# A change to a kernel

A Trainium2 kernel in Tile. Each change is traced through the code before it is run; then its result is given, and at the end why.

## The inputs

From the reference program:

~~~python
D_MODEL = 1024
BATCH = 1
SEQ = 1024
DEPTH = 1
PLE_DIM = 256
HEAD_DIM = 64
ATTN_WIDTH = D_MODEL // 2
ATTN_HEADS = ATTN_WIDTH // HEAD_DIM
SSM_WIDTH = D_MODEL - ATTN_WIDTH
SSM_GROUP = 16
SSM_GROUPS = SSM_WIDTH // SSM_GROUP
SSM_STATE = 64
MIX_WIDTH = ATTN_WIDTH + SSM_WIDTH
IN_WIDTH = 4 * ATTN_WIDTH + 2 * SSM_WIDTH
DILATED_CONFIGS = ((128, 1), (512, 4), (2048, 16))
BLOCK_Q = 128
EPS = 1e-6
DT_MIN = 1e-3
DT_MAX = 1e-1
kernel_name = "hymba_s5_longnet_hybrid"
_drawn_inputs = setup_inputs
def setup_inputs(seed: int = 0) -> dict:
    key = jax.random.key(seed)
    ks = jax.random.split(key, 24)
    f32 = jnp.float32
    nrm = lambda k, shape, scale: jax.random.normal(k, shape, f32) * scale
    x = nrm(ks[0], (BATCH, SEQ, D_MODEL), 1.0)
    p = nrm(ks[1], (DEPTH, BATCH, SEQ, PLE_DIM), 1.0)
    mix_norm = 1.0 + nrm(ks[2], (DEPTH, D_MODEL), 0.02)
    w_in = nrm(ks[3], (DEPTH, D_MODEL, IN_WIDTH), D_MODEL ** -0.5)
    q_norm = 1.0 + nrm(ks[4], (DEPTH, HEAD_DIM), 0.02)
    k_norm = 1.0 + nrm(ks[5], (DEPTH, HEAD_DIM), 0.02)
    n_idx = jnp.arange(SSM_STATE, dtype=f32)
    lambda_re = -0.5 + nrm(ks[6], (DEPTH, SSM_GROUPS, SSM_STATE), 0.01)
    lambda_im = math.pi * n_idx + nrm(ks[7], (DEPTH, SSM_GROUPS, SSM_STATE), 0.01)
    log_dt = jax.random.uniform(ks[8], (DEPTH, SSM_GROUPS), f32, math.log(DT_MIN), math.log(DT_MAX))
    b_re = nrm(ks[9], (DEPTH, SSM_GROUPS, SSM_STATE, SSM_GROUP), (2.0 * SSM_GROUP) ** -0.5)
    b_im = nrm(ks[10], (DEPTH, SSM_GROUPS, SSM_STATE, SSM_GROUP), (2.0 * SSM_GROUP) ** -0.5)
    c_re = nrm(ks[11], (DEPTH, SSM_GROUPS, SSM_GROUP, SSM_STATE), (2.0 * SSM_STATE) ** -0.5)
    c_im = nrm(ks[12], (DEPTH, SSM_GROUPS, SSM_GROUP, SSM_STATE), (2.0 * SSM_STATE) ** -0.5)
    d_skip = nrm(ks[13], (DEPTH, SSM_WIDTH), 1.0)
    w_glu = nrm(ks[14], (DEPTH, SSM_WIDTH, SSM_WIDTH), SSM_WIDTH ** -0.5)
    b_glu = nrm(ks[15], (DEPTH, SSM_WIDTH), 0.02)
    w_out = nrm(ks[16], (DEPTH, MIX_WIDTH, D_MODEL), MIX_WIDTH ** -0.5)
    ple_norm = 1.0 + nrm(ks[17], (DEPTH, D_MODEL), 0.02)
    w_ple_gate = nrm(ks[18], (DEPTH, D_MODEL, D_MODEL), D_MODEL ** -0.5)
    w_ple_proj = nrm(ks[19], (DEPTH, PLE_DIM, D_MODEL), PLE_DIM ** -0.5)
    return {"x": x, "p": p, "mix_norm": mix_norm, "w_in": w_in, "q_norm": q_norm,
            "k_norm": k_norm, "lambda_re": lambda_re, "lambda_im": lambda_im, "log_dt": log_dt,
            "b_re": b_re, "b_im": b_im, "c_re": c_re, "c_im": c_im, "d_skip": d_skip,
            "w_glu": w_glu, "b_glu": b_glu, "w_out": w_out, "ple_norm": ple_norm,
            "w_ple_gate": w_ple_gate, "w_ple_proj": w_ple_proj}
def setup_inputs(seed=0):
    import zlib
    import numpy as np
    out = dict(_drawn_inputs(seed))
    spreads = {}
    factors = {'mix_norm': 8.0,
     'q_norm': 8.0,
     'k_norm': 8.0,
     'lambda_re': 64.0,
     'lambda_im': 60.088,
     'log_dt': 60.4,
     'b_re': 64.0,
     'b_im': 64.0,
     'c_re': 64.0,
     'c_im': 64.0,
     'b_glu': 39.639,
     'ple_norm': 64.0,
     'p': 2.9,
     'w_ple_gate': 4.34,
     'w_ple_proj': 2.901}
    for name, (base, spread) in spreads.items():
        noise = np.random.default_rng([zlib.crc32(name.encode()), seed]).standard_normal(out[name].shape)
        drawn = base * np.exp(spread * noise) if base else spread * noise
        out[name] = __import__('jax').numpy.asarray(drawn.astype(out[name].dtype))
    for name, factor in factors.items():
        out[name] = (out[name] * factor).astype(out[name].dtype)
    return out
~~~

## The kernel

This version passes the check below. Parts that the changes do not touch are left out, as marked.

~~~python
import math
from contextlib import ExitStack
import numpy as np
import concourse.bass as bass
import concourse.tile as tile
from concourse import mybir
from concourse._compat import with_exitstack
F32 = mybir.dt.float32
F32R = mybir.dt.float32r
F16 = mybir.dt.float16
I32 = mybir.dt.int32
AF = mybir.ActivationFunctionType
OP = mybir.AluOpType
AX = mybir.AxisListType
BANKS = {"big": 2, "s": 3, "t": 2, "pv": 1}
PSUM = bass.MemoryType.PSUM
DRAM = bass.MemoryType.DRAM
AHEAD = 3000
WARM = 5
DT = 2
WQ = 1
XA = 1
MX = "S"
GL = "QV"
UE = "QV"
SB2 = "QQQQQQQV"
GA = 1
GB = ("big", "s", "big", "s")
LASTC = ((0, 512), (512, 768), (768, 1024))
YP = (1000, 1000)
SE = "VVVVVQVV"
XC = 512
RAW = (3, 2)
LE = "QQQQQQQQ"
HE = "VVVVVVVV"
EY = "QVQVQVQV"
LG = "QV"
LO = {"s": "QV", "a": "QV"}
LP = {"s": 3000, "a": 3000}
EM = "VVVV"
EG = "QQQQ"
EA = "QQ"
ATT = 100
GS = (1, 1, 1, 1, 1, 0, 0, 0)
VS = (1, 1, 1, 1, 1, 1, 1, 1)
VB = ("big", "big", "t", "big", "big", "big", "big", "big")
QB = ("big", "s", "big", "s")
VG = ((0, 1), (2,), (3,), (4,), (5,), (6,), (7,))
OS = (2,) * 8 + (3,) * 8
PB = {"prb": (2, 2), "hl": (2, 2), "pt": (3, 2)}
SB = (2, 1, 1, 1, 4, 4, 4, 6)
P = 128
S = 1024
D = 1024
KT = 8
NB = 8
H = 8
G = 32
EPS = 1e-6
MAGIC = 12582912.0
PIO2 = (1.5703125, 4.837512969970703125e-4, 7.54978995489188216e-8)
LN2 = (0.693359375, -2.12194440e-4)
EXPC = (1.9875691500e-4, 1.3981999507e-3, 8.3334519073e-3, 4.1665795894e-2, 1.6666665459e-1, 5.0000001201e-1)
SINC = (-1.9515295891e-4, 8.3321608736e-3, -1.6666654611e-1)
COSC = (2.443315711809948e-5, -1.388731625493765e-3, 4.166664568298827e-2)
@with_exitstack
def hybrid_layer(ctx: ExitStack, tc: tile.TileContext, a: dict, dbg=None):
    nc = tc.nc
    V, A, Q, T = nc.vector, nc.scalar, nc.gpsimd, nc.tensor
    E = {"Q": Q, "V": V}
    cp = ctx.enter_context(tc.tile_pool(name="cp", bufs=1))
    ps = ctx.enter_context(tc.tile_pool(name="ps", bufs=2, space=PSUM))
    dr = ctx.enter_context(tc.tile_pool(name="dr", bufs=1, space=DRAM))
    def bank(tag, name, shape=(P, 512)):
        return ps.tile(list(shape), F32, tag=tag, name=name, bufs=BANKS[tag])
    def const(name, shape, src):
        t = cp.tile(list(shape), F32, name=name)
        nc.sync.dma_start(t, src)
        return t
    def bcast_rows(ap, n):
        return ap.unsqueeze(0).to_broadcast([P, n])
    u_s = dr.tile([4, 8, P, P], F32, name="u_s")
    k_s = dr.tile([512, 240], F32, name="k_s")
    sg_s = dr.tile([512, S], F32, name="sg_s")
    sa_s = dr.tile([512, S], F32, name="sa_s")
    yg_s = dr.tile([512, S], F32, name="yg_s")
    h_s = dr.tile([D, S], F32, name="h_s")
    def mm3(o, lh, ll, rh, rl, first, last):
        T.matmul(o, lh, rh, start=first, stop=False)
        T.matmul(o, lh, rl, start=False, stop=False)
        T.matmul(o, ll, rh, start=False, stop=last)
    def rsqrt(pool, v, shape, tag, steps=3):
        y = pool.tile(list(shape), I32, tag=tag + "y", name=tag + "y")
        t = pool.tile(list(shape), F32, tag=tag + "t", name=tag + "t")
        V.tensor_scalar(y, v.bitcast(I32), 1, None, op0=OP.logical_shift_right)
        V.tensor_scalar(y, y, -1.0, float(0x5F3759DF), op0=OP.mult, op1=OP.add)
        f = y.bitcast(F32)
        for _ in range(steps):
            V.tensor_tensor(t, f, f, op=OP.mult)
            V.scalar_tensor_tensor(t, t, -0.5, v, op0=OP.mult, op1=OP.mult)
            V.scalar_tensor_tensor(f, t, 1.5, f, op0=OP.add, op1=OP.mult)
        return f
    ident = cp.tile([P, P], F32, name="ident")
    wp = ctx.enter_context(tc.tile_pool(name="wp", bufs=4, side="right"))
    rp = ctx.enter_context(tc.tile_pool(name="rp", bufs=2, side="right"))
    ph1 = ExitStack()
    rawp = [ph1.enter_context(tc.tile_pool(name="raw1", bufs=RAW[0], side="right"))]
    xp = ph1.enter_context(tc.tile_pool(name="xp", bufs=1, side="right"))
    mixn = xp.tile([P, KT], F32, name="mixn")
    MQ = {"Q": Q, "A": A, "S": nc.sync}
    ones = cp.tile([P, 1], F32, name="ones")
    warm = cp.tile([P, 1], F32, name="warm")
    with tc.high_priority(offset=2 * AHEAD):
        V.memset(ones, 1.0)
        A.activation(warm, ones, AF.Square)
        MQ[MX].dma_start(mixn, a["mix_norm"])
        wt_ = bank("t", "warm", (P, 256))
        for _ in range(WARM):
            T.matmul(wt_, ones.to_broadcast([P, P]), ones.to_broadcast([P, 256]), start=True, stop=True)
    sp = ExitStack()
    s1 = sp.enter_context(tc.tile_pool(name="s1", bufs=1))
    wbp = sp.enter_context(tc.tile_pool(name="wbp", bufs=2))
    def load_w(pool, src, k, c0, tagp="w", gain=None, nbuf=8, norm=None, lo="QV", pri=AHEAD):
        with tc.high_priority(offset=pri):
            return load_w_(pool, src, k, c0, tagp, gain, nbuf, norm, lo)
    def load_w_(pool, src, k, c0, tagp, gain, nbuf, norm, lo_on):
        raw = rawp[0].tile([P, 512], F32, tag="wr", name=f"{tagp}r{k}_{c0}")
        nc.sync.dma_start(raw, src[k * P:(k + 1) * P, c0:c0 + 512])
        th, tl = ("pg", "pg") if tagp == "pg" else (tagp + "h", tagp + "l")
        hi = pool.tile([P, 512], F32R, tag=th, name=f"{tagp}h{k}_{c0}", bufs=nbuf)
        lo = pool.tile([P, 512], F32R, tag=tl, name=f"{tagp}l{k}_{c0}", bufs=nbuf)
        if norm is not None:
            A.activation(ev(f"fro{k}"), raw, AF.Square, scale=mixn[:, k:k + 1], accum_out=norm)
        if gain is None:
            A.activation(hi, raw, AF.Copy)
            E[lo_on[k % len(lo_on)]].tensor_tensor(lo, raw, hi.bitcast(F32), op=OP.subtract)
        else:
            A.activation(hi, raw, AF.Copy, scale=gain)
            V.scalar_tensor_tensor(lo, raw, gain, hi.bitcast(F32), op0=OP.mult, op1=OP.subtract)
        return hi, lo
    xh = [xp.tile([P, S], F32R, name=f"xh{k}") for k in range(KT)]
    xl = [xp.tile([P, S], F32R, name=f"xl{k}") for k in range(KT)]
    rrp = ExitStack()
    rr = rrp.enter_context(tc.tile_pool(name="rr", bufs=1, side="right"))
    rrow = rr.tile([P, S], F32, name="rrow")
    xrp = ExitStack()
    xq = xrp.enter_context(tc.tile_pool(name="xq", bufs=1, side="right"))
    ss = xq.tile([P, S], F32, name="ss")
    col = cp.tile([P, 3 * NB], F32, name="col")
    rcol, rsq_, vcol = col[:, 0:NB], col[:, NB:2 * NB], col[:, 2 * NB:3 * NB]
    def stats(ss, name, out_col, out_row):
        t = bank("t", name + "c", (P, NB))
        for b in range(NB):
            T.matmul(t[:, b:b + 1], ss[:, b * P:(b + 1) * P], ones, start=True, stop=True)
        V.tensor_scalar(vcol, t, 1.0 / D, EPS, op0=OP.mult, op1=OP.add)
        r = rsqrt(cp, vcol, [P, NB], "rs")
        V.tensor_copy(out_col, r)
        for n in range(2):
# ... lines 159 to 165 left out
    for k in range(KT):
        xr = xq.tile([P, S], F32, tag="xr", name=f"xr{k}", bufs=4)
        with tc.high_priority(offset=AHEAD):
            nc.sync.dma_start(xr[:, 0:XC], a["x"][k * P:(k + 1) * P, 0:XC])
        wu.append(load_w(wp, a["w_in"], k, 2048))
        if XC < S:
            with tc.high_priority(offset=AHEAD):
                nc.sync.dma_start(xr[:, XC:], a["x"][k * P:(k + 1) * P, XC:])
        if k == 0:
            nc.sync.dma_start(ident, a["ident"])
        for n in range(2):
            c = slice(n * 512, (n + 1) * 512)
            with tc.high_priority(offset=AHEAD if k < XA else 0):
                A.activation(xh[k][:, c], xr[:, c], AF.Copy, scale=mixn[:, k:k + 1])
                V.scalar_tensor_tensor(xl[k][:, c], xr[:, c], mixn[:, k:k + 1], xh[k].bitcast(F32)[:, c],
                                       op0=OP.mult, op1=OP.subtract)
        for j in range(6):
# ... lines 183 to 186 left out
        if k == 0:
            A.activation(ss, xr, AF.Square)
        else:
            A.activation(xr, xr, AF.Square)
            (Q if k % 2 else V).tensor_tensor(ss, ss, xr, op=OP.add)
    uraw = [xq.tile([P, S], F32, tag="xr", name=f"uraw{f}", bufs=4) for f in range(4)]
    with tc.high_priority(offset=AHEAD):
        for j in range(6):
            A.activation(uraw[j // 2][:, (j % 2) * 512:(j % 2 + 1) * 512], acc[j], AF.Copy)
    acc = [bank("big", f"u{j}") for j in (6, 7)]
    for k in range(KT):
        for n in range(2):
            mm3(acc[n], wu[k][0][:, 3 * P:], wu[k][1][:, 3 * P:], xh[k][:, n * 512:(n + 1) * 512],
                xl[k][:, n * 512:(n + 1) * 512], k == 0, k == KT - 1)
    with tc.high_priority(offset=AHEAD):
        for n in range(2):
            A.activation(uraw[3][:, n * 512:(n + 1) * 512], acc[n], AF.Copy)
    with tc.high_priority(offset=AHEAD):
        stats(ss, "st1", rcol, rrow)
        V.tensor_tensor(rsq_, rcol, rcol, op=OP.mult)
    def p16(name):
        return s1.tile([P, G, 16], F32, tag="p16", name=name, bufs=7)
    def par(name, shape, src):
        t = p16(name) if len(shape) == 3 else s1.tile(list(shape), F32, name=name)
        for hf in range(2):
            nc.sync.dma_start(t[hf * 64:(hf + 1) * 64], src)
        return t
    lre = par("lre", [P, G], a["lambda_re"])
    lim = par("lim", [P, G], a["lambda_im"])
    ldt = s1.tile([P, G], F32, name="ldt")
# ... lines 217 to 221 left out
    dsk = s1.tile([P, 4], F32, name="dsk")
    nc.sync.dma_start(dsk, a["d_skip"])
    eye16 = s1.tile([P, 16], F32, name="eye16")
    nc.sync.dma_start(eye16, a["eye16"])
    sgn = s1.tile([P, 1], F32, name="sgn")
# ... lines 227 to 229 left out
    def tmp(shape=(P, G), dt=F32, tag=None, bufs=12):
        cnt[0] += 1
        return s1.tile(list(shape), dt, tag=tag or "tmp", name=f"tmp{cnt[0]}", bufs=bufs)
    def named(n, shape=(P, G)):
        return s1.tile(list(shape), F32, name=n)
    def tt(o, x, y, op):
        V.tensor_tensor(o, x, y, op=op)
        return o
    def ts(o, x, s, op, s2_=None, op2=None):
        if op2 is None:
            V.tensor_scalar(o, x, s, None, op0=op)
        else:
            V.tensor_scalar(o, x, s, s2_, op0=op, op1=op2)
        return o
    def stt(o, x, s, y, op, op2):
        V.scalar_tensor_tensor(o, x, s, y, op0=op, op1=op2)
        return o
    def exp_exact(o, x):
# ... lines 248 to 250 left out
        ts(kf, kf, MAGIC, OP.subtract)
        r = stt(tmp(), kf, -LN2[0], xc, OP.mult, OP.add)
        stt(r, kf, -LN2[1], r, OP.mult, OP.add)
        q = ts(tmp(), r, EXPC[0], OP.mult)
        for c in EXPC[1:]:
            stt(q, q, c, r, OP.add, OP.mult)
        stt(q, q, 1.0, r, OP.add, OP.mult)
        ts(q, q, 1.0, OP.add)
        ki = tmp((P, G), I32, tag="tmpi", bufs=2)
# ... lines 260 to 268 left out
    ts(kf, kf, MAGIC, OP.subtract)
    r = stt(tmp(), kf, -PIO2[0], th, OP.mult, OP.add)
    stt(r, kf, -PIO2[1], r, OP.mult, OP.add)
    stt(r, kf, -PIO2[2], r, OP.mult, OP.add)
    z = tt(tmp(), r, r, OP.mult)
    sn = ts(tmp(), z, SINC[0], OP.mult, SINC[1], OP.add)
    tt(sn, sn, z, OP.mult)
    stt(sn, sn, SINC[2], z, OP.add, OP.mult)
    stt(sn, sn, 1.0, r, OP.add, OP.mult)
    cs = ts(tmp(), z, COSC[0], OP.mult, COSC[1], OP.add)
    tt(cs, cs, z, OP.mult)
    stt(cs, cs, COSC[2], z, OP.add, OP.mult)
    stt(cs, cs, -0.5, z, OP.add, OP.mult)
    ts(cs, cs, 1.0, OP.add)
    fl = ts(tmp(), kf, 0.25, OP.mult, -0.375, OP.add)
    ts(fl, fl, MAGIC, OP.add)
    ts(fl, fl, MAGIC, OP.subtract)
    qd = stt(tmp(), fl, -4.0, kf, OP.mult, OP.add)
    hh = ts(tmp(), qd, 2.0, OP.is_ge)
    od = stt(qd, hh, -2.0, qd, OP.mult, OP.add)
    ev = ts(tmp(), od, -1.0, OP.mult, 1.0, OP.add)
    ts(hh, hh, -2.0, OP.mult, 1.0, OP.add)
# ... lines 291 to 320 left out
    def bc(x, n):
        return x.unsqueeze(2).to_broadcast([P, G, n])
# ... lines 323 to 330 left out
    pa, pb = named("pa", (P, G, 9)), named("pb", (P, G, 9))
    for hf, (x0, y0) in enumerate(((1.0, 0.0), (0.0, -1.0))):
        hs = slice(hf * 64, hf * 64 + 64)
        V.memset(pa[hs, :, 0], x0)
# ... lines 335 to 398 left out
    def feat_tile(w, f, n, tag, name):
        o = bank(tag, name)
        c = slice(n * 512, (n + 1) * 512)
        for k in range(KT):
            mm3(o, w[k][0][:, f * P:(f + 1) * P], w[k][1][:, f * P:(f + 1) * P],
                xh[k][:, c], xl[k][:, c], k == 0, k == KT - 1)
        return o
    def ev(name, shape=(P, 512)):
        return rp.tile(list(shape), F32, tag="ev", name=name, bufs=4)
    def wa(name, shape, dt=F32):
        return rp.tile(list(shape), dt, tag="wa", name=name, bufs=2)
    def wb(name, shape, dt=F32):
        return wbp.tile(list(shape), dt, tag="wb", name=name, bufs=2)
    for f in range(4):
        ust = [ev(f"ust{f}{e}", (P, 4, P)) for e in range(2)]
        for n in range(2):
# ... lines 415 to 417 left out
            for e in range(2):
              with tc.high_priority(offset=AHEAD):
                E[UE[e]].tensor_tensor(ust[e][:, :, n * 64:(n + 1) * 64].rearrange("p c (b h) -> p c b h", b=4),
                                ov[:, e], rv[:, e], op=OP.mult)
# ... lines 422 to 424 left out
    s2 = sp.enter_context(tc.tile_pool(name="s2", bufs=2))
    kz = s1.tile([P, 240], F32, name="kz")
    bm = [s1.tile([P, 4, 64], F32, name=f"bm{j}") for j in range(2)]
# ... lines 428 to 430 left out
    def q4(name, shape=(P, 4, P), tag="tt", bufs=SB[7]):
        return s2.tile(list(shape), F32, tag=tag, name=name, bufs=bufs)
    def over_l(x, n):
        return x.unsqueeze(3).to_broadcast([P, 4, n, 16])
    def over_c(x, n):
        return x.unsqueeze(2).to_broadcast([P, 4, n, 16])
    def ssm_kernels(f):
        wt = s2.tile([P, 8, P], F32, tag="wt", name=f"wt{f}", bufs=SB[1])
# ... lines 439 to 441 left out
        for h2 in range(2):
# ... lines 443 to 465 left out
            gts.append(gt)
        stt(kz[:, 112:128], eye16, dsk[:, f:f + 1], kp[:, 0:16], OP.mult, OP.add)
        A.activation(kz[:, 128:240], kp[:, 16:P], AF.Copy)
        nc.sync.dma_start(k_s[fr], kz)
# ... lines 470 to 473 left out
    def ssm_inputs(f):
        ut = s2.tile([P, 8, P], F32, tag="ut", name=f"ut{f}", bufs=SB[0])
        nc.sync.dma_start(ut.rearrange("p g k -> p (g k)"), u_s[f].rearrange("j (c g) k -> (j c) (g k)", g=8))
        return ut
# ... lines 478 to 483 left out
        def hi_(x):
            return x[:, gs].unsqueeze(3).to_broadcast([P, 4, 8, 16])
        def lo_(x):
            return x[:, gs].unsqueeze(2).to_broadcast([P, 4, 8, 16])
        def v4(x):
            return x.rearrange("p g (a b) -> p g a b", b=16)
        w = q4("ew" + nm)
        Q.tensor_tensor(v4(ec), hi_(eac), lo_(ebc), op=OP.mult)
        E[SE[4]].tensor_tensor(v4(w), hi_(eas), lo_(ebs), op=OP.mult)
        E[SE[5]].tensor_tensor(ec, ec, w, op=OP.subtract)
        w = q4("ex" + nm)
        Q.tensor_tensor(v4(es), hi_(eas), lo_(ebc), op=OP.mult)
        E[SE[6]].tensor_tensor(v4(w), hi_(eac), lo_(ebs), op=OP.mult)
        E[SE[7]].tensor_tensor(es, es, w, op=OP.add)
# ... lines 498 to 522 left out
    def ssm_out(f, h2, xpv, ygt, cps, ut, wt):
        cpw, nm = cps[h2], f"_{f}{h2}"
        uth, wth = ut[:, 4 * h2:4 * h2 + 4], wt[:, 4 * h2:4 * h2 + 4]
        yp = bank("s", "yp" + nm)
        for j in range(4):
            o = yp[:, j * P:(j + 1) * P]
            T.matmul(o, uth[:, j, :], wth[:, j, :], start=True, stop=False)
            T.matmul(o, xpv[:, j, :], cpw[:, j, 1:9, :].rearrange("p l c -> p (l c)"), start=False, stop=True)
        for e in range(2):
            A.activation(ygt[e][:, :, 4 * h2:4 * h2 + 4, :].rearrange("p i g c -> p g i c"),
                         yp.rearrange("p (g i c) -> p g i c", g=4, i=8)[:, :, 4 * e:4 * e + 4], AF.Gelu)
    def ssm_store(f, ygt):
        fr = slice(f * P, (f + 1) * P)
        for e in range(2):
            yt = bank("t", f"yt{f}{e}")
            for c in range(4):
                T.transpose(yt[:, c * P:(c + 1) * P],
                            ygt[1 - e][:, 3 - c].rearrange("p g c -> p (g c)"), ident)
            yo = wb(f"yo{f}{e}", (P, 8, 4, 16))
            A.activation(yo.rearrange("p b c h -> p c b h"),
                         yt.rearrange("p (c b h) -> p c b h", c=4, b=8), AF.Copy)
            nc.sync.dma_start(
                yg_s[fr].rearrange("p (b c e h) -> p b c e h", b=8, c=4, e=2)[:, :, :, e, :], yo)
    ker, inp, xpv, ygt = {0: ssm_kernels(0)}, {0: ssm_inputs(0)}, {}, {}
    for i in range(9):
        f, h2 = divmod(i, 2)
        if i < 8:
            xpv[i] = ssm_scan(f, h2, *ker[f][:2], inp[f])
            if not h2 and f < 3:
                ker[f + 1], inp[f + 1] = ssm_kernels(f + 1), ssm_inputs(f + 1)
        if i:
            f, h2 = divmod(i - 1, 2)
            if not h2:
                ygt[f] = [wa(f"ygt{f}{e}", (P, 4, 8, 16)) for e in range(2)]
            ssm_out(f, h2, xpv[i - 1], ygt[f], ker[f][1], inp[f], ker[f][2])
            if h2:
                ssm_store(f, ygt[f])
    sp.close()
    for c0, dst in ((2560, sg_s), (1536, sa_s)):
        w = [load_w(wp, a["w_in"], k, c0, lo=GL) for k in range(KT)]
        for f in range(4):
            for n in range(2):
                o = feat_tile(w, f, n, "big", f"g{c0}{f}{n}")
                gt_ = ev(f"gate{c0}{f}{n}")
                with tc.high_priority(offset=AHEAD):
                    V.tensor_tensor(gt_, o, rrow[:, n * 512:(n + 1) * 512], op=OP.mult)
                    A.activation(gt_, gt_, AF.Silu)
# ... lines 570 to 572 left out
    def tok_tiles(w, bs, names, tag):
        os_ = [bank(tag, name) for name in names]
        for k in range(KT):
            for o, b in zip(os_, bs):
                c = slice(b * P, (b + 1) * P)
                mm3(o, xh[k][:, c], xl[k][:, c], w[k][0], w[k][1], k == 0, k == KT - 1)
        return os_
    at = kvp.enter_context(tc.tile_pool(name="at", bufs=1))
    ph2 = ExitStack()
    b2 = ph2.enter_context(tc.tile_pool(name="b2", bufs=2))
    b3, turn = [], {}
    def b2t(tag, name, shape, bufs, dt=F32):
        return b2.tile(list(shape), dt, tag=tag, name=name, bufs=bufs)
    def buf(tag, name, shape, dt=F32):
        turn[tag] = turn.get(tag, 0) + 1
        i = b3 and turn[tag] % sum(PB[tag]) >= PB[tag][0]
        return b3[0].tile(list(shape), dt, tag=tag, name=name, bufs=PB[tag][1]) if i else \
            b2t(tag, name, shape, PB[tag][0], dt)
    def halves(name):
        return buf("hl", name, (P, 10, P), F16)
    qh, ql, ks = (at.tile([P, H, S], F16, name=n) for n in ("qh", "ql", "ks"))
    gv = b2t("prb", "gv", (P, 64), PB["prb"][0])
    vc = at.tile([P, 4, H, 2, 64], F16, name="vc")
    gq, gk = ev("gq", (P, 64)), ev("gk", (P, 64))
    nc.sync.dma_start(gq, bcast_rows(a["q_norm"], 64))
    nc.sync.dma_start(gk, bcast_rows(a["k_norm"], 64))
    gc = cp.tile([P, 4], F32, name="gc")
    gm, lm, igm = gc[:, 0:1], gc[:, 1:2], gc[:, 2:3]
    stt(gv, gq, -0.125, gk, OP.mult, OP.mult)
    V.tensor_reduce(gm, gv, axis=AX.X, op=OP.max)
    V.tensor_reduce(lm, gv, axis=AX.X, op=OP.min)
    stt(gm, lm, -1.0, gm, OP.mult, OP.max)
    ts(gm, gm, 1.0, OP.max)
    V.reciprocal(igm, gm)
    ts(gv, gv, igm, OP.mult)
    mask = const("mask", [P, 4 * P + 7 * 32], a["mask"])
    ts(mask, mask, igm, OP.mult, -1.0, OP.mult)
    def per_head(x):
        return x.unsqueeze(2).to_broadcast([P, 8, 64])
    for which, c0 in (("q", 0), ("k", 512)):
        w = [load_w(wp, a["w_in"], k, c0) for k in range(KT)]
        for bp in range(4):
            ms = rp.tile([P, 2, 8], F32, tag="ms", name=f"ms{which}{bp}")
            raws = []
            pair = (2 * bp, 2 * bp + 1)
            for b, o in zip(pair, tok_tiles(w, pair, [f"{which}{b}" for b in pair], QB[bp])):
                o = o.rearrange("p (h d) -> p h d", d=64)
                raw, sq = ev(f"raw{which}{b}", (P, 8, 64)), wa(f"sq{which}{b}", (P, 8, 64))
                with tc.high_priority(offset=100):
                    A.activation(sq, o, AF.Square)
                    if which == "q":
                        V.tensor_tensor(raw, o, gv.unsqueeze(1).to_broadcast([P, 8, 64]), op=OP.mult)
                    else:
                        A.activation(raw, o, AF.Copy)
                V.tensor_reduce(ms[:, b % 2], sq, axis=AX.X, op=OP.add)
                raws.append(raw)
            bs = slice(2 * bp, 2 * bp + 2)
            tt(ms, ms, rsq_[:, bs].unsqueeze(2).to_broadcast([P, 2, 8]), OP.mult)
            ts(ms, ms, 1.0 / 64, OP.mult, EPS, OP.add)
            rs = rsqrt(rp, ms, [P, 2, 8], "qs")
            tt(rs, rs, rcol[:, bs].unsqueeze(2).to_broadcast([P, 2, 8]), OP.mult)
            for b in (2 * bp, 2 * bp + 1):
                raw, c = raws[b % 2], slice(b * P, (b + 1) * P)
                Q.tensor_tensor(raw, raw, per_head(rs[:, b % 2]), op=OP.mult)
                if which == "q":
                    both = raw.unsqueeze(2).to_broadcast([P, 8, 2, 64])
                    hi, lo = (halves(f"{which}{n}{b}")[:, 0:8] for n in "hl")
                    hv, lv = (t_.rearrange("p h (u d) -> p h u d", u=2) for t_ in (hi, lo))
                    A.activation(hv, both, AF.Copy)
                    tt(lv, both, hv, OP.subtract)
                    nc.sync.dma_start(qh[:, :, c], hi, transpose=True)
                    nc.sync.dma_start(ql[:, :, c], lo, transpose=True)
                else:
                    hl = halves(f"{which}{b}")[:, 0:8]
                    A.activation(hl[:, :, 0:64], raw, AF.Copy)
                    tt(hl[:, :, 64:128], raw, hl[:, :, 0:64], OP.subtract)
                    nc.sync.dma_start(ks[:, :, c], hl, transpose=True)
    ma, ms_ = {}, {}
    def split(hi, lo, src, eng=Q):
        A.activation(hi, src, AF.Copy)
        eng.tensor_tensor(lo, src, hi.bitcast(F32), op=OP.subtract)
    def mdense(b, n):
        return mask[:, (3 - b) * P:(3 - b + n) * P]
    def mfar(b):
        return mask[:, 4 * P + (7 - b) * 32:4 * P + (7 - b) * 32 + P]
    dense_kb = {0: (0, 1), 1: (0, 2), 2: (0, 3), 3: (0, 4), 4: (3, 5), 5: (4, 6), 6: (4, 7), 7: (4, 8)}
    def far_scores(far, b, hd):
        for qq, st_ in ((qh, True), (ql, False)):
            for c in range(4):
                T.matmul(far[32 * c:32 * c + 32], qq[:, hd, b * P + 32 * c:b * P + 32 * c + 32],
                         ks[:, hd, 0:512].rearrange("p (b q) -> p b q", q=P)[:, :, 32 * c:32 * c + 32],
                         start=st_, stop=not st_, tile_position=(0, 32 * c))
    def attention():
        held = []
        def output(b):
            n, at_ = b // 4, atok.pop(b)
            gl = b3[0].tile([P, 4, P], F32, tag="ga", name=f"ga{b}", bufs=GA)
            nc.sync.dma_start(gl, sa_s.rearrange("(r p) t -> p r t", p=P)[:, :, b * P:(b + 1) * P])
            tp = bank("t", f"at{b}").rearrange("p (r t) -> p r t", t=P)
            for j in range(4):
                T.transpose(tp[:, j], at_[:, j], ident)
            tt(gl, tp, gl, OP.mult)
            if b % 4 == 0:
                ma[n] = quad(f"mah{n}"), quad(f"mal{n}")
            split(*(t_[:, b % 4] for t_ in ma[n]), gl.rearrange("p r t -> p (r t)"), E[EA[b % 2]])
        atok = {}
        for b in range(NB):
            k0, k1 = dense_kb[b]
            n, nf = k1 - k0, int(b >= 4)
            nt, m = n + nf, {0: 4, 1: 2}.get(b, 1)
            st = b2t("st", f"st{b}", (P, 24), 2)
            mx, mf, dn = (st[:, 8 * j:8 * j + 8] for j in range(3))
            pv = bank("pv", f"pv{b}").rearrange("p (h d) -> p h d", d=64)
            first = True
            def row_min(hd, out, sc, msk, init, acc_):
                V.tensor_tensor_reduce(out, sc, msk, gm, init, op0=OP.add, op1=OP.min, accum_out=acc_[:, hd:hd + 1])
            for h0 in range(0, H, m):
                pr_ = buf("prb", f"p{b}{h0}", (P, 5, P))
                sc = bank("s", f"sc{b}{h0}")
                if b == 7 and h0 % 4 == 0:
                    far7 = bank("t", f"far{b}{h0}")
                    for j in range(4):
                        far_scores(far7[:, j * P:(j + 1) * P], b, h0 + j)
                elif nf and b < 7:
                    far_scores(sc[:, n * P:nt * P], b, h0)
                for i in range(m):
                    for qq, st_ in ((qh, True), (ql, False)):
                        T.matmul(sc[:, i * n * P:(i + 1) * n * P], qq[:, h0 + i, b * P:(b + 1) * P],
                                 ks[:, h0 + i, k0 * P:k1 * P], start=st_, stop=not st_)
                if nf:
                    far = far7[:, h0 % 4 * P:(h0 % 4 + 1) * P] if b == 7 else sc[:, n * P:nt * P]
                    row_min(h0, pr_[:, 0], far, mfar(b), 3.3e38, mf)
                for i in range(m):
                    hc = slice(h0 + i, h0 + i + 1)
                    pb_ = pr_[:, i * nt:(i + 1) * nt]
                    row_min(h0 + i, pb_[:, nf:nt].rearrange("p a b -> p (a b)"), sc[:, i * n * P:(i + 1) * n * P],
                            mdense(n - 1, n), mf[:, hc] if nf else 3.3e38, mx)
                    A.activation(pb_, pb_, AF.Exp, bias=mx[:, hc], scale=-1.0, accum_out=dn[:, hc])
                na = m * nt
                hl = halves(f"hl{b}{h0}")
                V.tensor_copy(hl[:, 0:na], pr_[:, 0:na])
                E[LE[b]].tensor_tensor(hl[:, na:2 * na], pr_[:, 0:na], hl[:, 0:na], op=OP.subtract)
                pt = buf("pt", f"pt{b}{h0}", (P, 10, P), F16)
                nc.sync.dma_start(pt[:, 0:2 * na], hl[:, 0:2 * na], transpose=True)
                for i in range(m):
                    hd = h0 + i
                    end = hd == H - 1
                    for j in range(n):
                        for lp, lv in ((0, 0), (0, 1), (1, 0)):
                            T.matmul(pv[:, hd], pt[:, nf + i * nt + j + na * lp, :], vv[:, k0 + j, hd, lv, :],
                                     start=first, stop=end and not nf and j == n - 1 and lp == 1)
                            first = False
                    if nf:
                        for lp, lv in ((0, 0), (0, 1), (1, 0)):
                            for c in range(4):
                                T.matmul(pv[32 * c:32 * c + 32, hd], pt[:, na * lp, 32 * c:32 * c + 32],
                                         vc[:, c, hd, lv, :], start=False, stop=end and lp == 1,
                                         tile_position=(0, 32 * c))
                if h0 + m < H:
                    yield
            if b >= 2:
                for b_ in list(atok):
                    output(b_)
            V.reciprocal(dn, dn)
            ts(dn, dn, isv, OP.mult)
            atok[b] = wa(f"atok{b}", (P, 4, P))
            tt(atok[b].rearrange("p r (h d) -> p (r h) d", d=64), pv, dn.unsqueeze(2).to_broadcast([P, 8, 64]), OP.mult)
            if b >= 2:
                output(b)
            yield
    att = attention()
    def step(n):
        for _ in range(n):
            with tc.high_priority(offset=ATT):
                next(att, None)
    vv = at.tile([P, NB, H, 2, 64], F16, name="vv")
    sc_ = cp.tile([P, 12 + NB], F32, name="vscale")
    fro, sv, isv, rv = sc_[:, 0:8], sc_[:, 8:9], sc_[:, 9:10], sc_[:, 12:12 + NB]
    w = [load_w(wp, a["w_in"], k, 1024, norm=fro[:, k:k + 1]) for k in range(KT)]
    with tc.high_priority(offset=AHEAD):
        V.tensor_reduce(sc_[:, 10:11], fro, axis=AX.X, op=OP.add)
        fp = bank("t", "fp", (P, 1))
        T.matmul(fp, ones.to_broadcast([P, P]), sc_[:, 10:11], start=True, stop=True)
        V.tensor_copy(sc_[:, 11:12], fp)
        sr = rsqrt(cp, sc_[:, 11:12], [P, 1], "rs", 0)
        ts(sv, sr, 1024.0, OP.mult)
        V.reciprocal(isv, sv)
        ts(rv, rcol, sv, OP.mult)
    for g in VG:
      for b, o in zip(g, tok_tiles(w, g, [f"v{b}" for b in g], VB[g[0]])):
        if b == 4:
            for kb in range(4):
                for c in range(4):
                    nc.sync.dma_start(vc[32 * kb:32 * kb + 32, c], vv[32 * c:32 * c + 32, kb])
        with tc.high_priority(offset=AHEAD):
            o3 = o.rearrange("p (h d) -> p h d", d=64)
            A.activation(vv[:, b, :, 0, :], o3, AF.Copy, scale=rv[:, b:b + 1])
            stt(vv[:, b, :, 1, :], o3, rv[:, b:b + 1], vv[:, b, :, 0, :], OP.mult, OP.subtract)
        step(VS[g[-1]])
    ph1.close()
    rawp[0] = ctx.enter_context(tc.tile_pool(name="raw2", bufs=RAW[1], side="right"))
    mpx = ExitStack()
    mp = mpx.enter_context(tc.tile_pool(name="mp", bufs=6, side="right"))
    b3.append(ph2.enter_context(tc.tile_pool(name="b3", bufs=2, side="right")))
    def quad(name):
        return mp.tile([P, 4, 512], F32R, tag="mx", name=name, bufs=6)
    def ld(name):
        return ev(name)
    bg = cp.tile([P, 4], F32, name="bg")
    nc.sync.dma_start(bg, a["b_glu"])
    ts(bg, bg, 0.5, OP.mult)
    w = [load_w(wp, a["w_glu"], k, 0, lo=LG) for k in range(4)]
    yg = []
    for n in range(2):
        yg.append((quad(f"ygh{n}"), quad(f"ygl{n}")))
        for k in range(4):
            y = ld(f"yl{k}{n}")
            with tc.high_priority(offset=YP[n]):
                nc.sync.dma_start(y, yg_s[k * P:(k + 1) * P, n * 512:(n + 1) * 512])
                split(yg[n][0][:, k], yg[n][1][:, k], y, E[EY[4 * n + k]])
    for n in range(2):
        c = slice(n * 512, (n + 1) * 512)
        ms_[n] = quad(f"msh{n}"), quad(f"msl{n}")
        for f in range(4):
            o = bank("big", f"glu{f}{n}")
            for k in range(4):
                mm3(o, w[k][0][:, f * P:(f + 1) * P], w[k][1][:, f * P:(f + 1) * P], yg[n][0][:, k], yg[n][1][:, k],
                    k == 0, k == 3)
            y = ld(f"ym{f}{n}")
            nc.sync.dma_start(y, yg_s[f * P:(f + 1) * P, c])
            gl = ld(f"gm{f}{n}")
            nc.sync.dma_start(gl, sg_s[f * P:(f + 1) * P, c])
            E[EG[f]].tensor_tensor(y, y, gl, op=OP.mult)
            A.activation(gl, o, AF.Tanh, bias=bg[:, f:f + 1], scale=0.5)
            stt(y, gl, 1.0, y, OP.add, OP.mult)
            split(ms_[n][0][:, f], ms_[n][1][:, f], y, E[EM[f]])
            step(GS[4 * n + f])
    def out_proj(part, src, scale, done):
        w = {}
        for sec in range(2):
            for k in range(4):
                w[k, sec] = load_w(wp, a["w_out"], k + 4 * (part == "s"), sec * 512, lo=LO[part], pri=LP[part])
        for n in range(2):
            c = slice(n * 512, (n + 1) * 512)
            for f in range(KT):
                sec, fs = f // 4, slice(f % 4 * P, (f % 4 + 1) * P)
                xr = ev(f"xo{part}{f}{n}")
                nc.sync.dma_start(xr, src[f * P:(f + 1) * P, c])
                o = bank("big", f"o{part}{f}{n}")
                for k in range(4):
                    if part == "s":
                        oo, xs = o, (t_[:, k] for t_ in ms_[n])
                    else:
                        oo = o.rearrange("p (b t) -> p b t", t=P)
                        xs = (t_.rearrange("p b (r t) -> p b r t", t=P)[:, :, k] for t_ in ma[n])
                    mm3(oo, w[k, sec][0][:, fs], w[k, sec][1][:, fs], *xs, k == 0, k == 3)
                stt(xr, o, scale, xr, OP.mult, OP.add)
                done(f, n, c, xr)
                if part == "s":
                    step(OS[n * 8 + f])
    def spill(f, n, c, xr):
        nc.sync.dma_start(h_s[f * P:(f + 1) * P, c], xr)
    out_proj("s", a["x"], 0.5, spill)
    step(64)
    ph2.close()
    kvp.close()
    hp = ctx.enter_context(tc.tile_pool(name="hp", bufs=1))
    ssb = hp.tile([P, S], F32, name="ssb")
    plen = hp.tile([P, KT], F32, name="plen")
    nc.sync.dma_start(plen, a["ple_norm"])
    hh_ = [hp.tile([P, S], F32R, name=f"hh{k}") for k in range(KT)]
    hl_ = [hp.tile([P, S], F32R, name=f"hl{k}") for k in range(KT)]
    def finish(f, n, c, xr):
        A.activation(hh_[f][:, c], xr, AF.Copy)
        tt(hl_[f][:, c], xr, hh_[f].bitcast(F32)[:, c], OP.subtract)
        if f == 0:
            A.activation(ssb[:, c], xr, AF.Square)
        else:
            A.activation(xr, xr, AF.Square)
            E[SB2[f]].tensor_tensor(ssb[:, c], ssb[:, c], xr, op=OP.add)
    out_proj("a", h_s, 1.0, finish)
    rrow = hp.tile([P, S], F32, name="rrow2")
    mpx.close()
    ep = ctx.enter_context(tc.tile_pool(name="ep", bufs=24, side="right"))
    def page(name, dt=F32R):
        return ep.tile([P, 512], dt, tag="pg", name=name, bufs=24)
    stats(ssb, "st2", rcol, rrow)
    pp = {}
    for k in range(2):
        for n in range(2):
            pp[k, n] = page(f"ph{k}{n}"), page(f"pl{k}{n}")
            pr_ = ld(f"pr{k}{n}")
            nc.sync.dma_start(pr_, a["p"][k * P:(k + 1) * P, n * 512:(n + 1) * 512])
            split(*pp[k, n], pr_)
    for sec in range(2):
        w = [load_w(wp, a["w_ple_gate"], k, sec * 512, gain=plen[:, k:k + 1]) for k in range(KT)]
        wq = [load_w(ep, a["w_ple_proj"], k, sec * 512, "pg", nbuf=24) for k in range(2)]
        for fi in range(4):
            f = sec * 4 + fi
            fs = slice(fi * P, (fi + 1) * P)
            last = f == 7
            def proj():
                for n in range(2):
                    es.append(bank("t", f"pe{f}{n}"))
                    for k in range(2):
                        mm3(es[n], wq[k][0][:, fs], wq[k][1][:, fs], *pp[k, n], k == 0, k == 1)
            def gate(os_, cs):
                for k in range(KT):
                    for o, c in zip(os_, cs):
                        mm3(o[:, 0:c.stop - c.start], w[k][0][:, fs], w[k][1][:, fs], hh_[k][:, c], hl_[k][:, c],
                            k == 0, k == KT - 1)
            def store(o, c):
                n, d, m = c.start // 512, slice(c.start % 512, (c.stop - 1) % 512 + 1), c.stop - c.start
                hs, gt_ = (page(f"{x}{f}{c.start}", F32)[:, 0:m] for x in ("hs", "gg"))
                Q.tensor_tensor(hs, hh_[f].bitcast(F32)[:, c], hl_[f].bitcast(F32)[:, c], op=OP.add)
                tt(gt_, o[:, 0:m], rrow[:, c], OP.mult)
                A.activation(gt_, gt_, AF.Sigmoid)
                tt(gt_, es[n][:, d], gt_, OP.mult)
                (V if last else Q).tensor_tensor(gt_, gt_, hs, op=OP.add)
                nc.sync.dma_start(a["out"][f * P:(f + 1) * P, c], gt_)
            es = []
            if last:
                proj()
                for c in LASTC:
                    o = bank("big" if c[0] % 1024 == 0 else "s", f"gt{f}{c[0]}")
                    gate([o], [slice(*c)])
                    store(o, slice(*c))
            else:
                cs = [slice(0, 512), slice(512, S)]
                os_ = [bank(GB[fi], f"gt{f}{n}") for n in range(2)]
                gate(os_, cs)
                proj()
                for o, c in zip(os_, cs):
                    store(o, c)
def _tokens(x):
    f = x.shape[1]
    y = np.asarray(x).reshape(8, 16, 2, 4, f)[:, :, ::-1, ::-1, :]
    return np.ascontiguousarray(y.transpose(4, 0, 3, 2, 1).reshape(f, S))
def _untokens(y):
    f = y.shape[0]
    x = np.asarray(y).reshape(f, 8, 4, 2, 16).transpose(1, 4, 3, 2, 0)[:, :, ::-1, ::-1, :]
    return np.ascontiguousarray(x.reshape(S, f))
def _w_in_columns():
    n = np.arange(3072)
    n[2048:2560] = n[2048:2560].reshape(4, 8, 16).transpose(0, 2, 1).reshape(512)
    return n
def _mask():
# ... lines 920 to 923 left out
    def lnn(dl):
        n = ((dl >= 0) & (dl <= 128)).astype(int) + ((dl >= 0) & (dl % 4 == 0) & (dl <= 512)) \
            + ((dl >= 0) & (dl % 16 == 0) & (dl <= 2048))
        return np.where(n > 0, np.log(np.maximum(n, 1)), neg).astype(np.float32)
    m = np.zeros((P, 4 * P + 7 * 32), np.float32)
    for i, d in enumerate((3, 2, 1, 0)):
        m[:, i * P:(i + 1) * P] = lnn(off[:, None] + 128 * d - off[None, :])
    s = np.arange(32)
    e2, h2 = 1 - s // 16, s % 16
    for i, d in enumerate((7, 6, 5, 4, 3, 2, 1)):
        k = (8 * h2 + 4 * e2)[None, :] + c[:, None]
        m[:, 4 * P + i * 32:4 * P + (i + 1) * 32] = neg if d == 1 else lnn(off[:, None] + 128 * d - k)
    return m
def _layout(inputs):
    i = {k: np.asarray(v) for k, v in inputs.items()}
    c = np.ascontiguousarray
    def cols(v):
        return c(v.reshape(-1, P).T)
    return {
# ... lines 943 to 963 left out
        "eye16": c(np.tile(np.eye(16, dtype=np.float32), (8, 1))),
        "mask": _mask(),
    }
def kernel(**inputs):
# ... lines 968 to 971 left out
    for name, v in _layout(inputs).items():
        arrays[f"in_{name}"] = v
        aps[name] = nc.dram_tensor(f"in_{name}", v.shape, mybir.dt.from_np(v.dtype), kind="ExternalInput").ap()
    aps["out"] = nc.dram_tensor("out_t", (D, S), F32, kind="ExternalOutput").ap()
    with tile.TileContext(nc, schedule_with_timeline_sim=True) as tc:
        hybrid_layer(tc, aps)
    r = run_bass_kernel_spmd(nc, [arrays], core_ids=[0])
    return _untokens(r.results[0]["out_t"])[None]
~~~

## The check

Each version is built for the chip and then run in the instruction-level simulator with its race detector on. The run must end, and the outputs must be finite and agree with the reference within bounds. A version can fail by a data race, a semaphore race, a deadlock, NaN or inf, wrong values, a read of memory that it has not written, or a refusal by the build. The simulator fills memory that was never written with NaN and refuses most reads of bytes that still belong to an earlier tile. Tile gives a tile its slot at its first write; tiles of one tag take their slots in the order in which the code first writes them, while other ready work may be reordered; a deadlock over slots is found when the kernel is built.

## Change 1, to the kernel above

~~~diff
--- before.py
+++ after.py
@@ -27,6 +27,9 @@
 GA = 1
 GB = ("big", "s", "big", "s")
 LASTC = ((0, 512), (512, 768), (768, 1024))
+FP = 1000
+BO = (1, 2, 3, 7, 6, 5, 4, 0)
+NA = (1, 0)
 YP = (1000, 1000)
 SE = "VVVVVQVV"
 XC = 512
@@ -40,13 +43,13 @@
 EM = "VVVV"
 EG = "QQQQ"
 EA = "QQ"
-ATT = 100
-GS = (1, 1, 1, 1, 1, 0, 0, 0)
-VS = (1, 1, 1, 1, 1, 1, 1, 1)
+ATT = 300
+GS = (2, 2, 2, 2, 0, 0, 0, 0)
+VS = (0, 1, 1, 1, 2, 2, 2, 2)
 VB = ("big", "big", "t", "big", "big", "big", "big", "big")
 QB = ("big", "s", "big", "s")
 VG = ((0, 1), (2,), (3,), (4,), (5,), (6,), (7,))
-OS = (2,) * 8 + (3,) * 8
+OS = (2, 1, 1, 1, 1, 1, 1, 1) + (4,) * 8
 PB = {"prb": (2, 2), "hl": (2, 2), "pt": (3, 2)}
 SB = (2, 1, 1, 1, 4, 4, 4, 6)
 P = 128
@@ -672,11 +675,11 @@
             for j in range(4):
                 T.transpose(tp[:, j], at_[:, j], ident)
             tt(gl, tp, gl, OP.mult)
-            if b % 4 == 0:
+            if n not in ma:
                 ma[n] = quad(f"mah{n}"), quad(f"mal{n}")
             split(*(t_[:, b % 4] for t_ in ma[n]), gl.rearrange("p r t -> p (r t)"), E[EA[b % 2]])
         atok = {}
-        for b in range(NB):
+        for i_, b in enumerate(BO):
             k0, k1 = dense_kb[b]
             n, nf = k1 - k0, int(b >= 4)
             nt, m = n + nf, {0: 4, 1: 2}.get(b, 1)
@@ -730,14 +733,14 @@
                                          tile_position=(0, 32 * c))
                 if h0 + m < H:
                     yield
-            if b >= 2:
+            if i_ >= 2:
                 for b_ in list(atok):
                     output(b_)
             V.reciprocal(dn, dn)
             ts(dn, dn, isv, OP.mult)
             atok[b] = wa(f"atok{b}", (P, 4, P))
             tt(atok[b].rearrange("p r (h d) -> p (r h) d", d=64), pv, dn.unsqueeze(2).to_broadcast([P, 8, 64]), OP.mult)
-            if b >= 2:
+            if i_ >= 2:
                 output(b)
             yield
     att = attention()
@@ -768,7 +771,7 @@
             o3 = o.rearrange("p (h d) -> p h d", d=64)
             A.activation(vv[:, b, :, 0, :], o3, AF.Copy, scale=rv[:, b:b + 1])
             stt(vv[:, b, :, 1, :], o3, rv[:, b:b + 1], vv[:, b, :, 0, :], OP.mult, OP.subtract)
-        step(VS[g[-1]])
+        step(VS[b])
     ph1.close()
     rawp[0] = ctx.enter_context(tc.tile_pool(name="raw2", bufs=RAW[1], side="right"))
     mpx = ExitStack()
@@ -799,25 +802,27 @@
                 mm3(o, w[k][0][:, f * P:(f + 1) * P], w[k][1][:, f * P:(f + 1) * P], yg[n][0][:, k], yg[n][1][:, k],
                     k == 0, k == 3)
             y = ld(f"ym{f}{n}")
-            nc.sync.dma_start(y, yg_s[f * P:(f + 1) * P, c])
             gl = ld(f"gm{f}{n}")
-            nc.sync.dma_start(gl, sg_s[f * P:(f + 1) * P, c])
-            E[EG[f]].tensor_tensor(y, y, gl, op=OP.mult)
-            A.activation(gl, o, AF.Tanh, bias=bg[:, f:f + 1], scale=0.5)
-            stt(y, gl, 1.0, y, OP.add, OP.mult)
-            split(ms_[n][0][:, f], ms_[n][1][:, f], y, E[EM[f]])
+            with tc.high_priority(offset=FP):
+                nc.sync.dma_start(y, yg_s[f * P:(f + 1) * P, c])
+                nc.sync.dma_start(gl, sg_s[f * P:(f + 1) * P, c])
+                E[EG[f]].tensor_tensor(y, y, gl, op=OP.mult)
+                A.activation(gl, o, AF.Tanh, bias=bg[:, f:f + 1], scale=0.5)
+                stt(y, gl, 1.0, y, OP.add, OP.mult)
+                split(ms_[n][0][:, f], ms_[n][1][:, f], y, E[EM[f]])
             step(GS[4 * n + f])
     def out_proj(part, src, scale, done):
         w = {}
         for sec in range(2):
             for k in range(4):
                 w[k, sec] = load_w(wp, a["w_out"], k + 4 * (part == "s"), sec * 512, lo=LO[part], pri=LP[part])
-        for n in range(2):
+        for i, n in enumerate((0, 1) if part == "s" else NA):
             c = slice(n * 512, (n + 1) * 512)
             for f in range(KT):
                 sec, fs = f // 4, slice(f % 4 * P, (f % 4 + 1) * P)
                 xr = ev(f"xo{part}{f}{n}")
-                nc.sync.dma_start(xr, src[f * P:(f + 1) * P, c])
+                with tc.high_priority(offset=FP):
+                  nc.sync.dma_start(xr, src[f * P:(f + 1) * P, c])
                 o = bank("big", f"o{part}{f}{n}")
                 for k in range(4):
                     if part == "s":
@@ -826,10 +831,11 @@
                         oo = o.rearrange("p (b t) -> p b t", t=P)
                         xs = (t_.rearrange("p b (r t) -> p b r t", t=P)[:, :, k] for t_ in ma[n])
                     mm3(oo, w[k, sec][0][:, fs], w[k, sec][1][:, fs], *xs, k == 0, k == 3)
-                stt(xr, o, scale, xr, OP.mult, OP.add)
-                done(f, n, c, xr)
+                with tc.high_priority(offset=FP):
+                    stt(xr, o, scale, xr, OP.mult, OP.add)
+                    done(f, n, c, xr)
                 if part == "s":
-                    step(OS[n * 8 + f])
+                    step(OS[i * 8 + f])
     def spill(f, n, c, xr):
         nc.sync.dma_start(h_s[f * P:(f + 1) * P, c], xr)
     out_proj("s", a["x"], 0.5, spill)
~~~

### Trace

1. The hunks, in order.
- New constants `FP`, `BO`, `NA`.
- `ATT` 100→300; `GS`, `VS`, `OS` change how many generator trips are traced at each `step`.
- `output`: `ma[n]` (tag "mx", 6 slots) is created on `n not in ma`.
- Block loop follows `BO`; touches "st", "pv", "prb", "hl", "pt", "s", "t", `vv`, `vc`.
- `output` gated by `i_ >= 2`; touches `atok` (tag "wa", 2 slots), "ga" in `b3[0]`, `quad`.
- `step(VS[g[-1]])` becomes `step(VS[b])`, inside the inner loop.
- GLU epilogue under priority `FP`; both "ev" tiles are made before their DMAs.
- `out_proj`: part "a" runs n = 1, 0; priorities; `OS[i * 8 + f]`.

2. Trips per block. A block gives H/m trips, the last ending at the final `yield`: block 0 (m=4) 2, block 1 (m=2) 4, others 8. In `BO` order: block 1 trips 1-4, block 2 5-12, block 3 13-20, block 7 21-28, block 6 29-36, block 5 37-44, block 4 45-52, block 0 53-54.
Cumulative steps: `VS` after b=0..7: 0, 1, 2, 3, 5, 7, 9, 11. `GS`: 13, 15, 17, 19 after n=0, f=0..3, then none. `OS`: 21 at f=0, then 22..28 through n=0; 32, 36, ..., 56 in n=1. All 54 trips are traced, and `step(64)` finds the generator exhausted, handled by `next(att, None)`.

3. Is `vv` written before a trip reads it? Block 1 reads `vv[:, 0]` and `vv[:, 1]`; trip 1 is traced after b=1 is written (`VS[0]`=0). Block 2 reads `vv[:, 0..2]`, starting at trip 5, after b=4. Blocks 3 and 7 come after the V loop. `vc` is filled at b==4 from `vv[.., 0..3]`; its first reader is block 7 at trip 21. `isv` is written before the loop. Every read has an earlier writer.

4. Are `b3` and `quad` present at the first `output`? The first call is at i_=2, the end of block 3, trip 20, inside `out_proj("s")` at n=0, f=0, long after `b3.append`. Trips 1-11 run with `b3` empty, and `buf` falls to `b2t` because `b3 and ...` is falsy. Each "prb", "hl", "pt" tile is consumed in its own trip, so the slots turn over.

5. Tag "wa", 2 slots. `atok1` is written at trip 4, `atok2` at trip 12. At trip 20 the loop `for b_ in list(atok): output(b_)` traces the transposes reading both before `atok3` is written. Other "wa" users (`ygt`, `sq`) lie earlier. `pv` (one bank) is released by the `tt` writing `atok`, which has a slot each time. No third live tile.

6. Tag "mx", 6 slots. `ygh0, ygl0, ygh1, ygl1` take four, `msh0, msl0` the last two. `msh1, msl1` take the slots of `yg[0]`, whose readers are the GLU n=0 matmuls. `mah0, mal0` at trip 20 take those of `yg[1]`, read by GLU n=1, traced before trip 20.
`mah1, mal1` are created at `output(7)`, trip 28, and need the slots of `ms_[0]`. Are all readers of `ms_[0]` ahead of that write? Trip 28 is reached by `step(OS[7])`, traced after `mm3` of f=7, n=0, the last reader. The count lands exactly: 11 + 8 + 2 + 7 = 28.
Can those readers depend on trip 28 through slots? The f=7 matmuls need a "big" bank, freed by `stt` of f=5, which needs `xr` in "ev", freed by `spill` DMAs. Attention uses neither "big" nor "ev". No cycle.

7. Is all of `ma[n]` written before part "a" reads it? `ma[0]` slices `b % 4`: 1, 2, 3 at trip 20, 0 at trip 54. `ma[1]`: 3 (block 7), 2, 1, 0 at trips 28, 36, 44, 52. With `n not in ma` block 1 creates `ma[0]` and block 7 `ma[1]`; neither is recreated. Block 0 has i_=7, so it is output and `atok` ends empty. In `output`, `n` is its own local `b // 4`.

8. Block 0 last and block 7 early. `st` is fresh per block: `mf` is written by `row_min(h0, pr_[:, 0], ...)` before being used as init, only when `nf`. `first = True` per block gives one `start=True` on `pv`; the Trainium skill, "PSUM — Partial Sum Buffer", states that this clears the bank's written-bits on the quadrants written, here all four, so later heads overwrite on first touch. Block order does not enter.
`far7` in tag "t" (2 banks) lives for four trips: 21-24 and 25-28. Other "t" tiles in that window: `at7` at trip 28, traced after the last `row_min` on `far7`. `out_proj` uses only "big". The `v2` tile in "t" (`VB[2]`) is consumed at once, and blocks 1-2 use no "t". At most two live.

9. GLU epilogue. `y` is first written by its DMA, then `gl`, the same order as before. Each iteration holds two "ev" slots of four and releases them after `split`. For n=1 the `split` into `ms_[1]` waits on GLU n=0 matmuls, which need `yg[0]` (loaded earlier in "ev" order) and "big" banks freed by the n=0 `Tanh`. Priority reorders only ready work; the language description has Tile track read and write dependencies per tile and emit the semaphores, and no instruction, operand or engine is new.

10. `out_proj("a")` with n=1 first. `h_s[f, c]` was spilled for both halves in part "s". `finish` writes `ssb[:, c]` by `A.activation(ssb[:, c], xr, AF.Square)` at f==0 of each half, then adds in f order; the read of `ssb[:, c]` depends on that write. `hh_`, `hl_` column halves are independent. `stats` reads `ssb` after both halves; part of `stats` is left out, and the change does not touch it. For part "s", i equals n, so `OS` indices 0..15 are in range.

11. Tag "wh"/"wl", 8 slots, against priority `LP`. Part "s" weights wait for slots of the V and GLU weights, whose readers do not depend on attention. Trips 1-11 between V tiles put score matmuls on TensorE but hold no weight slot. Part "a" weights wait for part "s" matmuls of n=1, which read `ms_[1]` only. No wait leads back.

12. Space. No tile, shape or `bufs` is added. `ph1.close()` comes after trip 11; `raw2`, `mp`, `b3` reuse its bytes after the V matmuls, which attention does not gate.

13. Weighing. No fault follows from the printed lines. The riskiest new access is the first write of `mah1, mal1` at trip 28 into the slots of `ms_[0]`; it is closed by `step(OS[i * 8 + f])` standing after `mm3` of f=7, with `OS[0..7]` summing to 9 on top of 19. The remaining risk is a slot cycle from the new priorities that the hand trace missed. The version is expected to pass.

Verdict before the run: it passes the check (chance of passing: 85 in 100).

### Result

The version passed the check.

## Why change 1 passed

A near version read memory that it had not written, or went out of bounds:

~~~text
RuntimeError: Attempt to read data for sbuf tensor vv_3100 (id: 566) accessed memory that's potentially conflicting with
  - ut2_1313 (line 478, id: 293)
~~~

From that version to this one:

~~~diff
--- before.py
+++ after.py
@@ -772,5 +772,5 @@
             A.activation(vv[:, b, :, 0, :], o3, AF.Copy, scale=rv[:, b:b + 1])
             stt(vv[:, b, :, 1, :], o3, rv[:, b:b + 1], vv[:, b, :, 0, :], OP.mult, OP.subtract)
-        step(VS[g[-1]])
+        step(VS[b])
     ph1.close()
     rawp[0] = ctx.enter_context(tc.tile_pool(name="raw2", bufs=RAW[1], side="right"))
~~~

The exposed place is the V loop, where attention trips are traced between the writes of `vv`. The rule comes from the code: a block's PV matmul reads `vv[:, k0 + j, hd, lv, :]` over its whole `dense_kb` range, so those slices must be written before the trip is traced. `BO` now starts with block 1, range (0, 2), which reads `vv[:, 0]` and `vv[:, 1]`.

`step(VS[b])` keeps this right. `VS[0]` is 0, so no trip follows b=0, and trip 1 follows the writes of b=1. Block 2 starts at trip 5, after b=4.

The near version has `step(VS[g[-1]])`, also inside the inner loop. For g = (0, 1) it takes `VS[1]` = 1 already after b=0, so trip 1 is traced before `vv[:, 1]` has a writer. The message names `vv_3100` and `ut2_1313`, a tile of `s2`, closed by `sp.close()`, that still owned the bytes. It does not name the instruction; the likely reader is the matmul with j=1.

The original kernel has the same `step(VS[g[-1]])`. There the block order protected it: the first two trips were block 0, range (0, 1), reading only `vv[:, 0]`.

On the chip (not run) that read would likely give stale values for heads 0 and 1 of block 1.

The trace in hindsight. Step 3 decided it: "trip 1 is traced after b=1 is written (`VS[0]`=0)" is the fact the near version lacks.

Step 2 has one false number: "32, 36, ..., 56 in n=1". Eight steps of 4 from 28 end at 60; the generator is still exhausted after 54 trips.

Step 13 ranked `mah1, mal1` riskiest, while the fault a run shows is the `vv` read closed in step 3. Step 10 touched the partly left-out `stats`, and step 12 formed no space sum. The pass settles both, and the slot-cycle doubt of step 13, for the build and the simulator only.

To carry over. When a change reorders the blocks of a generator that is stepped inside a producer loop, count the trips traced after each producer iteration, grouped iterations included, and compare the slices the new first block reads with those already written.
